# A change to a kernel

A Trainium2 kernel in Tile for eight cores. Each change is traced through the code before it is run; then its result is given, and at the end why.

## The inputs

From the reference program:

~~~python
D_MODEL = 1024
BATCH = 1
SEQ = 256
DEPTH = 2
HEAD_DIM = 64
N_GROUPS = 4
GROUP_WIDTH = D_MODEL // N_GROUPS
GROUP_HEADS = GROUP_WIDTH // HEAD_DIM
MIX_WIDTH = N_GROUPS * GROUP_WIDTH
IN_COLS = 9 * GROUP_WIDTH
MOBA_BLOCK = 256
MOBA_TOPK = 3
MOBA_QCHUNK = 16
DILATED_CFGS = ((128, 1), (512, 4), (2048, 16))
BAND = 128
CONV_WIDTH = 31
FFN_CONV_WIDTH = 3
D_FF = 2816
N_MEM = 256
ROPE_THETA = 10000.0
EPS = 1e-6
ATTN_SCALE = HEAD_DIM ** -0.5
kernel_name = 'hybrid_moba_dilated_conformer_block'
_drawn_inputs = setup_float32
def setup_float32(seed: int = 0) -> dict:
    key = jax.random.key(0)
    ks = jax.random.split(key, 24)
    f32 = jnp.float32
    def nrm(k, shape, scale):
        return jax.random.normal(k, shape, f32) * scale
    def gain(k, shape):
        return 1.0 + 0.02 * jax.random.normal(k, shape, f32)
    return {
        'x': nrm(ks[0], (BATCH, SEQ, D_MODEL), 1.0),
        'mem': nrm(ks[1], (BATCH, N_MEM, D_MODEL), 1.0),
        'norm_mix': gain(ks[2], (DEPTH, D_MODEL)),
        'w_in': nrm(ks[3], (DEPTH, D_MODEL, IN_COLS), D_MODEL ** -0.5),
        'q_norm_a': gain(ks[4], (DEPTH, HEAD_DIM)),
        'k_norm_a': gain(ks[5], (DEPTH, HEAD_DIM)),
        'q_norm_b': gain(ks[6], (DEPTH, HEAD_DIM)),
        'k_norm_b': gain(ks[7], (DEPTH, HEAD_DIM)),
        'q_norm_m': gain(ks[8], (DEPTH, HEAD_DIM)),
        'k_norm_m': gain(ks[9], (DEPTH, HEAD_DIM)),
        'mem_norm': gain(ks[10], (DEPTH, D_MODEL)),
        'w_mem_kv': nrm(ks[11], (DEPTH, D_MODEL, 2 * GROUP_WIDTH), D_MODEL ** -0.5),
        'conv_w': nrm(ks[12], (DEPTH, CONV_WIDTH, GROUP_WIDTH), CONV_WIDTH ** -0.5),
        'conv_b': nrm(ks[13], (DEPTH, GROUP_WIDTH), 0.02),
        'conv_ln_g': gain(ks[14], (DEPTH, GROUP_WIDTH)),
        'conv_ln_b': nrm(ks[15], (DEPTH, GROUP_WIDTH), 0.02),
        'w_conv_out': nrm(ks[16], (DEPTH, GROUP_WIDTH, GROUP_WIDTH), GROUP_WIDTH ** -0.5),
        'out_norm': gain(ks[17], (DEPTH, MIX_WIDTH)),
        'w_out': nrm(ks[18], (DEPTH, MIX_WIDTH, D_MODEL), MIX_WIDTH ** -0.5),
        'norm_ffn': gain(ks[19], (DEPTH, D_MODEL)),
        'w_up': nrm(ks[20], (DEPTH, D_MODEL, 2 * D_FF), D_MODEL ** -0.5),
        'ffn_conv_w': nrm(ks[21], (DEPTH, FFN_CONV_WIDTH, 2 * D_FF), FFN_CONV_WIDTH ** -0.5),
        'ffn_conv_b': nrm(ks[22], (DEPTH, 2 * D_FF), 0.02),
        'w_down': nrm(ks[23], (DEPTH, D_FF, D_MODEL), D_FF ** -0.5),
    }
def setup_float32(seed=0):
    import zlib
    import numpy as np
    out = dict(_drawn_inputs(seed))
    spreads = {}
    factors = {'q_norm_a': 7.508,
     'k_norm_a': 6.61,
     'q_norm_b': 7.186,
     'k_norm_b': 6.813,
     'q_norm_m': 5.41,
     'k_norm_m': 5.119,
     'mem_norm': 3.676,
     'conv_ln_g': 4.91,
     'conv_ln_b': 5.162,
     'out_norm': 2.747,
     'norm_ffn': 3.852,
     'ffn_conv_b': 3.697}
    for name, (base, spread) in spreads.items():
        noise = np.random.default_rng([zlib.crc32(name.encode()), seed]).standard_normal(out[name].shape)
        drawn = base * np.exp(spread * noise) if base else spread * noise
        out[name] = __import__('jax').numpy.asarray(drawn.astype(out[name].dtype))
    for name, factor in factors.items():
        out[name] = (out[name] * factor).astype(out[name].dtype)
    return out
def setup_inputs():
    return {k: jnp.asarray(v).astype(jnp.bfloat16) for k, v in setup_float32(0).items()}
~~~

## The kernel

This version passes the check below. Parts that the changes do not touch are left out, as marked.

~~~python
from contextlib import ExitStack
import numpy as np
import ml_dtypes
from concourse import mybir
import concourse.bass as bass
AF = mybir.ActivationFunctionType
ALU = mybir.AluOpType
AX = mybir.AxisListType
ET = mybir.EngineType
f32 = mybir.dt.float32
f16 = mybir.dt.float16
bf = mybir.dt.bfloat16
GROUPS = [list(range(8))]
EPS = 1e-6
NEG = -1e30
LNEXP = "natural_log_exp_and_others"
SILU = "silu_and_others"
GAINS = ("q_norm_a", "k_norm_a", "q_norm_b", "k_norm_b", "q_norm_m", "k_norm_m")
CLAMP = -43.0
DIAG = (16, 26)
def input_shard_spec():
    return {"mem": (None, ("core_a", "core_b", "hbm"), None)}
# ... lines 23 to 33 left out
    bias = []
# ... lines 35 to 44 left out
def kernel(tc, ins, outs):
    nc = tc.nc
    V, S, P, T, D = nc.vector, nc.scalar, nc.gpsimd, nc.tensor, nc.sync
# ... lines 48 to 59 left out
    def dma(out, in_, eng=None):
        i = (eng or D).dma_start(out=out, in_=in_)
        for g in gate[0] or ():
            tc.add_manual_dep(i.ins, g.ins.name, mybir.DependencyInfo(mybir.DependencyClass.Sync, mybir.DependencyReason.DATA), reason="order")
        return i
# ... lines 65 to 68 left out
    with tc.sbuf_pool(name="sb", bufs=1) as sb, tc.psum_pool(name="pp", bufs=1) as pp, \
            tc.manual_schedule(engines={ET.PE, ET.DVE, ET.Activation, ET.Pool}):
        cnt = [0]
        def ps(bank, shape, dt=f32):
            cnt[0] += 1
            n = int(np.prod(shape[1:]))
            t = pp.tile([128, 512 if dt == f32 else 1024], dt, name=f"bank{bank}_{cnt[0]}", tag=f"bank{bank}")
            v = t[0 : shape[0], 0:n]
            if len(shape) == 3:
                v = v.rearrange("p (a b) -> p a b", a=shape[1])
            elif len(shape) == 4:
                v = v.rearrange("p (a b c) -> p a b c", a=shape[1], b=shape[2])
            return v
        def st(shape, dt, name):
            cnt[0] += 1
            return sb.tile(shape, dt, name=f"{name}_{cnt[0]}")
        def sc(shape, dt, name, bufs=1):
            cnt[0] += 1
            return sb.tile(shape, dt, name=f"{name}_{cnt[0]}", tag=name, bufs=bufs)
        def bank_group():
            first = []
            def mm(out, lhsT, rhs, stop=False):
                i = T.matmul(out, lhsT, rhs, start=not first, stop=stop, skip_group_check=True)
                first.append(i)
                return i
            return mm
        def bc_mid(ap, k):
            return ap.unsqueeze(1).to_broadcast([ap.shape[0], k, ap.shape[1]])
        def bc_in(ap, n):
            return ap.unsqueeze(2).to_broadcast([ap.shape[0], ap.shape[1], n])
# ... lines 99 to 103 left out
        idh, cen0, cen1 = hcon[:, 0, :], hcon[:, 1, :], hcon[:, 2, :]
# ... lines 105 to 111 left out
        bias = st([128, 384], f32, "bias")
# ... lines 113 to 122 left out
        wdn = [st([128, 3, 1024], bf, f"wdn{l}") for l in range(2)]
        def load_self(l, parts=1, engs=(None, None)):
            n = 8 // parts
            for h in range(parts):
                for j in range(4):
                    src = (selfcol, selfcol + 256, memcol + 2048, selfcol + 512)[j]
                    dma(w4[l][:, n * h : n * h + n, 64 * j : 64 * j + 64],
                        ins["w_in"][l][128 * n * h : 128 * n * (h + 1), bass.ds(src, 64)].rearrange("(k p) c -> p k c", p=128), engs[h])
        def load_kv(l, js=range(2)):
            for j in js:
                dma(wkv[l][:, :, 64 * j : 64 * j + 64],
                    ins["w_mem_kv"][l][:, bass.ds(memcol + 256 * j, 64)].rearrange("(k p) c -> p k c", p=128))
        def load_conv(l, js=range(3), n=4):
            for j in js:
                if j == 2 and n == 4:
                    dma(wco[l][:], ins["w_conv_out"][l].rearrange("(k p) c -> p k c", p=128))
                    continue
                dma(wcv[l][:, n * j : n * j + n, :],
                    ins["w_in"][l][128 * n * j : 128 * n * (j + 1), 1536:2048].rearrange("(k p) c -> p k c", p=128))
        def load_out_conv(l):
            dma(woc[l][:], ins["w_out"][l][512:768, :].rearrange("(k p) c -> p k c", p=128))
        def load_out(l, part):
            w = ins["w_out"][l]
            if part == 0:
                dma(wo[l][0:64, 0:4, :], w[bass.ds(dyn * 64, 256), :].rearrange("(k p) c -> p k c", p=64))
            elif part == 1:
                dma(wo[l][:, 4:6, :], w[bass.ds(ndyn * 64, 256), :].rearrange("(k p) c -> p k c", p=128))
            else:
                dma(wo[l][64:128, 0:4, :], w[768:1024, :].rearrange("(k p) c -> p k c", p=64))
        def load_up(l, j, a=0, b=8):
            dma(wup[l][:, a:b, 352 * j : 352 * j + 352],
                ins["w_up"][l][128 * a : 128 * b, bass.ds(pid * 352 + 2816 * j, 352)].rearrange("(k p) c -> p k c", p=128))
        def load_fr():
            for gv, j in ((0, 0), (1, 0), (0, 1), (1, 1)):
                c = bass.ds(pid * 352 + 2816 * gv, 352)
                if j == 0:
                    dma(fr[3 * gv : 3 * gv + 3, :, :], ins["ffn_conv_w"][:, :, c].rearrange("l j c -> j l c"))
                else:
                    dma(fr[6 + gv : 7 + gv, :, :], ins["ffn_conv_b"][:, c].rearrange("(o l) c -> o l c", o=1))
        def load_down(l, parts=range(2)):
            if 0 in parts:
                dma(wdn[l][:, 0:2, :], ins["w_down"][l][bass.ds(pid * 352, 256), :].rearrange("(k p) c -> p k c", p=128))
            if 1 in parts:
                dma(wdn[l][0:96, 2, :], ins["w_down"][l][bass.ds(pid * 352 + 256, 96), :])
# ... lines 167 to 173 left out
        on = ins["out_norm"]
# ... lines 175 to 202 left out
        eps1, eps256 = eps[:, 0:1], eps[:, 1:2]
# ... lines 204 to 216 left out
        NP = 4
        KP = 8 // NP
# ... lines 219 to 228 left out
        def hview(key, i):
            t = hts[key][i]
            return t[:, :, 32:288] if key == "m" else t[:]
        def hk(key, k):
            return hview(key, k // KP)[:, k % KP, :]
        def warm(bank, n):
            p = ps(bank, [128, 4, 128])
            for _ in range(n):
                i = T.matmul(p, ones[:], bc_mid(ones[:], 4), start=True, stop=True)
            return i
        def rstd(out, src, bias_ap, scale=1.0):
            act(out, src, AF.Ln, bias=bias_ap, scale=scale)
            act(out, out, AF.Exp, scale=-0.5)
# ... lines 242 to 248 left out
        def scale_kv(l, eng):
            if eng is P:
                for h in range(2):
                    a = slice(4 * h, 4 * h + 4)
                    P.tensor_tensor(wks[l][:, a, :], wkv[l][:, a, :], bc_in(gmem[:, l, a], 128), ALU.mult)
            else:
                for k in range(8):
                    act(wks[l][:, k, :], wkv[l][:, k, :], AF.Copy, scale=gmem[:, l, k : k + 1])
# ... lines 257 to 262 left out
        def gather_mem():
            with tc.collective(replica_groups=GROUPS, shared_outs=[mhT[:]], sems=1) as cc:
                inc = cc.remote_dma_broadcast_einops(
                    mhT[:].rearrange("p k (R f) -> p k R f", R=8), mr[:], remote_sem=cc.sems[0], repeat="R p k f -> S p k R f")
                cc.wait_inc(cc.sems[0], inc, acquire=[mhT[:]])
        mcol0 = st([128, 2, 2], f32, "mcol0")
        def start_own():
            P.tensor_copy(idf[:], idb[:])
            p = ps(6, [128, 8, 32], bf)
            for k in range(8):
                T.transpose(p[:, k, :], xm[0:32, 128 * k : 128 * k + 128], idb[0:32, 0:32])
            S.copy(xT[:], p)
        def start_ms():
            V.tensor_scalar(mcol0[:, 1, :], ssx[:], 2.0 ** -18, None, ALU.mult)
            rstd(mcol0[:, 0, :], mcol0[:, 1, :], eps256)
        def start_msb():
            p = ps(4, [128, 256])
            for t in range(2):
                ids = st([128, 128], f16, f"ids{t}")
                V.tensor_scalar(ids[:], idb[:], mcol0[:, 0, t : t + 1], None, ALU.mult)
                T.matmul(p[:, 128 * t : 128 * t + 128], onesh[:], ids[:], start=True, stop=True)
            return p
        def end_msb(p):
            S.copy(msm[:, 1:9, 0:32], p.rearrange("p (a b) -> p a b", a=8))
# ... lines 287 to 291 left out
        def start_tabs():
            G = ps(7, [128, 4, 2, 64])
            for j in range(4):
                T.matmul(G[:, j, :, :], pick[:, j, :], gr[:], start=True, stop=True)
            def copies():
                S.copy(Gs[:], G)
                for l in range(2):
                    V.tensor_tensor(tabA[l][:, :, 2, :], bc_mid(Gs[:, 2, l, :], 2), bc_mid(Gs[:, 3, l, :], 2), ALU.mult)
            def tabs(l, G, ts=range(2)):
                eng = V if l == 0 else P
                sw = bass.AP(G.tensor, G.offset + 64 * l + 32, [list(G.ap[0]), [128, 2], [-32, 2], [1, 32]])
                for t in ts:
                    eng.tensor_tensor(tabA[l][:, t, 0:2, :], G[:, 0:2, l, :], bc_mid(csT[:, t, 0, :], 2), ALU.mult)
                    cs1 = csT[:, t, 1, :].rearrange("p (h d) -> p h d", h=2)
                    cs1 = cs1.unsqueeze(1).to_broadcast([128, 2, 2, 32])
                    eng.tensor_tensor(tabB[l][:, t, :, :].rearrange("p b (h d) -> p b h d", h=2), sw, cs1, ALU.mult)
            tabs_of.append(lambda l, ts=range(2): tabs(l, Gs[:], ts))
            copies()
        def start_cw():
            p = ps(4, [128, 2, 62], bf)
            for l in range(2):
                T.transpose(p[:, l, :], cw[:, l, :], idb[0:62, 0:62])
            V.tensor_copy(cvT[:, :, 22:84], p)
        def start_cva():
            p = ps(2, [128, 2, 14], bf)
            for l in range(2):
                T.transpose(p[:, l, :], cva[:, l, :], idb[0:14, 0:14])
            S.copy(cvT[:, :, 8:14], p[:, :, 8:14])
            act(cvT[:, :, 0:8], p[:, :, 0:8], AF.Copy, scale=1.0 / 16)
        def start_cvb():
            p = ps(0, [128, 2, 8], bf)
            for l in range(2):
                T.transpose(p[:, l, :], cvb[:, l, :], idb[0:8, 0:8])
            V.tensor_copy(cvT[:, :, 14:22], p)
        def start_fr():
            p2 = ps(1, [128, 2, 3, 8], bf)
            for l in range(2):
                for t in range(3):
                    w = min(128, 352 - 128 * t)
                    T.transpose(p2[0:w, l, t, :], fr[:, l, 128 * t : 128 * t + w], idb[0:8, 0:8])
            V.tensor_copy(fT[:, :, 0:2, :], p2[:, :, 0:2, :])
            return V.tensor_copy(fT[0:96, :, 2, :], p2[0:96, :, 2, :])
        dgc = [st([128, 2 * n, 128], f16, f"dgc{l}") for l, n in enumerate(DIAG)]
        def conv_diag(l, a, b, eng):
            eng.tensor_tensor(dgc[l][:, a:b, :], bc_mid(idb[:], b - a), bc_in(cvT[:, l, 22 + a : 22 + b], 128), ALU.mult)
        made = [0, 0]
        def diags(l, n):
            for _ in range(n):
                a, b = made[l], min(made[l] + 4, 2 * DIAG[l])
                if a < b:
                    conv_diag(l, a, b, P)
                made[l] = b
        def diags_v(l, n, eng=V):
            for _ in range(n):
                a, b = made[l], min(made[l] + 4, 2 * DIAG[l])
                for j in range(a, b):
                    if eng is S:
                        act(dgc[l][:, j, :], idb[:], AF.Copy, scale=cvT[:, l, 22 + j : 23 + j])
                        continue
                    V.tensor_scalar(dgc[l][:, j, :], idb[:], cvT[:, l, 22 + j : 23 + j], None, ALU.mult)
                made[l] = b
        for t in range(2):
            for k in range(8):
                T.transpose(xps[k % 2][:, k // 2, 128 * t : 128 * t + 128], xs[:, t, 128 * k : 128 * k + 128], idb[:])
            V.tensor_tensor_reduce(out=(junk, junk2)[t], in0=xs[:, t, :], in1=xs[:, t, :], scale=1.0, scalar=0.0,
                                   op0=ALU.mult, op1=ALU.add, accum_out=ssx[:, t : t + 1])
        gp0 = ps(7, [128, 2, 16], bf)
        for l in range(2):
            T.transpose(gp0[:, l, :], cvm[:, l, :], idb[0:16, 0:16])
        gmix = st([128, 2, 8], f32, "gmix")
        V.tensor_scalar(gmix[:], gp0[:, :, 0:8], 1.0 / 16, None, ALU.mult)
        gmem = st([128, 2, 8], f32, "gmem")
        V.tensor_copy(gmem[:], gp0[:, :, 8:16])
# ... lines 365 to 367 left out
        def x_out(k):
            V.tensor_scalar(hk("m", 2 * k), xps[0][:, k, :], gmix[:, 0, 2 * k : 2 * k + 1], None, ALU.mult)
            act(hk("m", 2 * k + 1), xps[1][:, k, :], AF.Copy, scale=gmix[:, 0, 2 * k + 1 : 2 * k + 2])
        x_out(0)
        raw = sc([128, 8, 32], bf, "rawm")
        V.tensor_copy(raw[:], xmT_p[:, :, 32:64])
        V.tensor_tensor(sq0[:], raw[:], raw[:], ALU.mult)
        warm(5, 2)
        mp0 = ps(5, [128, 32])
        for k in range(8):
            T.matmul(mp0, ones[:], sq0[:, k, :], start=(k == 0), stop=(k == 7))
        warm(3, 3)
        rm = st([128, 32], f32, "rm")
        x_out(1)
        rstd(rm[:], mp0, eps1)
        x_out(2)
        x_out(3)
# ... lines 385 to 394 left out
        C_FFN, C_ON, C_ONC, C_CB, C_LG, C_LB, C_CW = 0, 8, 14, 16, 18, 20, 22
        kmT = [st([64, 256], f16, f"kmT{l}") for l in range(2)]
        vmm = [None, None]
        def mem_steps(l, b0, b1):
            o = {}
            def proj_k():
                o["kt"] = ps(b0, [64, 2, 256])
                for k in range(8):
                    T.matmul(o["kt"][:, 0, :], wks[l][:, k, 0:64], mhT[:, k, :], start=(k == 0), stop=(k == 7))
            def proj_v():
                o["vp"] = ps(b1, [128, 2, 64])
                for t in range(2):
                    for k in range(8):
                        T.matmul(o["vp"][:, t, :], mhT[:, k, 128 * t : 128 * t + 128], wks[l][:, k, 64:128], start=(k == 0), stop=(k == 7))
            def squares():
                o["sq"] = sc([64, 256], bf, "ksq")
                act(o["sq"][:], o["kt"][:, 0, :], AF.Square)
            def sums():
                T.matmul(o["kt"][:, 1, :], ones[0:64, 0:64], o["sq"][:], start=True, stop=True)
            def stats():
                o["rs"] = sc([64, 256], f32, "krs")
                rstd(o["rs"][:], o["kt"][:, 1, :], eps1[0:64], 16.0)
            def copied():
                vmm[l] = sc([128, 2, 64], f16, "vm")
                S.copy(vmm[l][:], o["vp"])
            def scaled():
                V.tensor_tensor(kmT[l][:], o["kt"][:, 0, :], o["rs"][:], ALU.mult)
            return proj_k, proj_v, squares, sums, stats, copied, scaled
        def mix(l, x, extra=()):
            steps = list(extra)
            add = lambda t, f: steps.append((t, len(steps), f))
            o = {}
            def a_proj(t):
                if t == 0:
                    o["pq"] = [ps(2 + t, [128, 256]) for t in range(2)]
                for k in range(8):
                    T.matmul(o["pq"][t], hk("m", k)[:, 128 * t : 128 * t + 128], w4[l][:, k, :], start=(k == 0), stop=(k == 7))
            def a_ms():
                o["e"] = sc([128, 2], f32, "ae")
                if l == 0:
                    o["rv"] = mcol0[:, 0, :]
                    V.tensor_scalar(o["e"][:], mcol0[:, 1, :], EPS / 256, EPS, ALU.add, ALU.mult)
                else:
                    mc = sc([128, 2, 8], f32, "amc")
                    V.tensor_tensor(mc[:], msm[:, 1:9, 32:34].rearrange("p r a -> p a r"), bc_mid(own8, 2), ALU.mult)
                    mv = sc([128, 2, 2], f32, "amv")
                    V.tensor_reduce(mv[:], mc[:].rearrange("p a (t q) -> p a t q", t=2), AX.X, ALU.add)
                    V.tensor_scalar(o["e"][:], mv[:, 1, :], EPS / 256, EPS, ALU.add, ALU.mult)
                    o["rv"] = mv[:, 0, :]
            def a_ev(t):
                qf = o["qf", t] = sc([128, 4, 64], f16, f"qf{t}")
                S.copy(qf[:].rearrange("p a b -> p (a b)"), o["pq"][t])
                sq = o["sq", t] = sc([128, 3, 64], f32, f"asq{t}")
                act(sq[:], qf[:, 0:3, :], AF.Square)
            def a_rope(t):
                qf = o["qf", t]
                t1 = o["t1", t] = sc([128, 3, 64], f16, f"t1{t}")
                V.tensor_tensor(t1[:], qf[:, 0:3, :], tabA[l][:, t, :, :], ALU.mult)
                t2 = o["t2", t] = sc([128, 2, 64], f16, f"t2{t}")
                pa = qf[:, 0:2, :]
                swapped = bass.AP(pa.tensor, pa.offset + 32, [list(pa.ap[0]), [64, 2], [-32, 2], [1, 32]])
                V.tensor_tensor(t2[:].rearrange("p b (h d) -> p b h d", h=2), swapped,
                                tabB[l][:, t, :, :].rearrange("p b (h d) -> p b h d", h=2), ALU.mult)
            def a_red(t):
                ss = o["ss", t] = sc([128, 3], f32, f"ass{t}")
                V.tensor_reduce(ss[:], o["sq", t][:], AX.X, ALU.add)
                rstd(ss[:], ss[:], o["e"][:, t : t + 1], 1.0 / 64)
                V.tensor_tensor(o["t1", t][:, 0:2, :], o["t1", t][:, 0:2, :], o["t2", t][:], ALU.add)
            def a_qn(t):
                qn = o["qn", t] = sc([128, 3, 64], f16, f"qn{t}")
                V.tensor_tensor(qn[:], o["t1", t][:], bc_in(o["ss", t][:], 64), ALU.mult)
                o["tp", t] = ps(t, [64, 2, 128], f16)
                for j in range(2):
                    T.transpose(o["tp", t][:, j, :], qn[:, j, :], idh)
                if t == 0:
                    o["tm"] = ps(7, [64, 2, 128], f16)
                T.transpose(o["tm"][:, t, :], qn[:, 2, :], idh)
            def a_v():
                v = o["v"] = sc([128, 2, 128], f16, "v")
                for t in range(2):
                    dst = v[:, t, :].rearrange("p (a b) -> p a b", a=2)
                    src = bc_mid(o["qf", t][:, 3, :], 2)
                    if l == 0:
                        act(dst, src, AF.Copy, scale=o["rv"][:, t : t + 1])
                    else:
                        P.tensor_scalar(dst, src, o["rv"][:, t : t + 1], None, ALU.mult)
            def a_qkT(t):
                if t == 0:
                    o["qkT"] = sc([64, 2, 2, 128], f16, "qkT")
                    V.tensor_copy(o["qkT"][:, 0, :, :], o["tp", t])
                else:
                    V.tensor_copy(o["qkT"][:, 1, :, :], o["tp", t])
                    o["qmT"] = sc([64, 1, 128], f16, "qmT")
                    S.copy(o["qmT"][:], o["tm"][:, bass.ds(pid // 4, 1), :])
            def a_s0():
                for n, s in (("lg", [128, 384]), ("nm", [128, 3]), ("sm", [128, 3]), ("ars", [128, 3])):
                    o[n] = sc(s, f32, n)
                o["pr"] = sc([128, 640], f16, "pr")
                o["pT"] = sc([128, 5, 128], f16, "pT")
                o["lp", 0] = ps(2, [128, 128])
                T.matmul(o["lp", 0], o["qkT"][:, 0, 0, :], o["qkT"][:, 0, 1, :], start=True, stop=True)
            def a_s1():
                o["lp", 1] = ps(3, [128, 256])
                T.matmul(o["lp", 1].rearrange("p (a b) -> p a b", a=2), o["qkT"][:, 1, 0, :], o["qkT"][:, :, 1, :], start=True, stop=True)
            def a_s2():
                o["lp", 2] = ps(6, [128, 256])
                T.matmul(o["lp", 2], o["qmT"][:, 0, :], kmT[l][:], start=True, stop=True)
            RNG = ((0, 128), (128, 384), (384, 640))
            def a_max(i):
                a, b = RNG[i]
                lp = o["lp", i]
                if i < 2:
                    V.tensor_tensor_reduce(out=o["lg"][:, a:b], in0=lp, in1=bias[:, a:b], scale=-1.0, scalar=1e38,
                                           op0=ALU.add, op1=ALU.min, accum_out=o["nm"][:, i : i + 1])
                    act(o["pr"][:, a:b], o["lg"][:, a:b], AF.Exp, bias=o["nm"][:, i : i + 1], scale=-1.0, accum_out=o["sm"][:, i : i + 1])
                else:
                    o["nmi"] = V.tensor_reduce(o["nm"][:, 2:3], lp, AX.X, ALU.max, negate=True)
                    gate[0] = gate[0] if l == 0 else [o["nmi"]]
                    act(o["pr"][:, a:b], lp, AF.Exp, bias=o["nm"][:, 2:3], accum_out=o["sm"][:, 2:3])
            def a_pn(i):
                a, b = RNG[i]
                V.reciprocal(o["ars"][:, i : i + 1], o["sm"][:, i : i + 1])
                V.tensor_scalar(o["pr"][:, a:b], o["pr"][:, a:b], o["ars"][:, i : i + 1], None, ALU.mult)
                n = (b - a) // 128
                o["pt", i] = ps((0, 1, 7)[i], [128, n, 128], f16)
                for j in range(n):
                    T.transpose(o["pt", i][:, j, :], o["pr"][:, a + 128 * j : a + 128 * j + 128], idh)
            def a_pT(i):
                a, b = (0, 1, 3)[i], (1, 3, 5)[i]
                if i == 1:
                    V.tensor_copy(o["pT"][:, a:b, :], o["pt", i])
                else:
                    S.copy(o["pT"][:, a:b, :], o["pt", i])
            def a_pv(i):
                v, pT = o["v"], o["pT"]
                if i == 0:
                    o["po"] = ps(2, [128, 256])
                    T.matmul(o["po"][:, 0:128], v[:, 0, :], pT[:, 0, :], start=True, stop=True)
                elif i == 1:
                    T.matmul(o["po"][:, 128:256], v[:, 0, :], pT[:, 1, :], start=True, stop=False)
                    T.matmul(o["po"][:, 128:256], v[:, 1, :], pT[:, 2, :], start=False, stop=True)
                elif i == 3:
                    po = o["po"].rearrange("p (a b) -> p a b", a=8)
                    gate[0] = [S.copy(snd[:], po) if l == 0 else V.tensor_copy(snd[:], po)]
                else:
                    pm = ps(6, [128, 128])
                    for j in range(2):
                        T.matmul(pm[64:128, :], vmm[l][:, j, :], pT[:, 3 + j, :], start=(j == 0), stop=(j == 1), tile_position=(0, 64))
                    gate[0].append(S.copy(snd[64:128, bass.ds(dyn, 4), :], pm[64:128, :].rearrange("p (a b) -> p a b", a=4)))
            def a_send():
                rcv = o["rcv"] = sc([128, 8, 32], f16, "rcv")
                with tc.collective(replica_groups=GROUPS, shared_outs=[rcv[:]], sems=1) as cc:
                    inc = cc.remote_dma_broadcast_einops(rcv[:], snd[:], remote_sem=cc.sems[0], rearrange="R p S f -> S p R f")
                    cc.wait_inc(cc.sems[0], inc, acquire=[rcv[:]])
            def c_win(i):
                if i == 0:
                    o["win"] = sc([128, 8, 64], f16, "win")
                    o["rw"] = sc([128, 64], f16, "rw")
                    (V if l == 0 else P).tensor_copy(o["rw"][:].rearrange("p (a b) -> p a b", a=2), msm[:, bass.ds(pid, 2), 0:32])
                for q in range(i * NP // 2, (i + 1) * NP // 2):
                    (V if l == 0 or q >= 2 else P).tensor_tensor(o["win"][:, KP * q : KP * q + KP, :], hts["m"][q][:, :, bass.ds(pid * 32, 64)], bc_mid(o["rw"][:], KP), ALU.mult)
            def c_proj(i):
                if i == 0:
                    o["cp"] = ps(4, [128, 4, 64])
                    o["cmm"] = bank_group()
                for k in range(4 * i, 4 * i + 4):
                    for c in range(4):
                        o["cmm"](o["cp"][:, c, :], wcv[l][:, k, 128 * c : 128 * c + 128], o["win"][:, k, :], stop=(k == 7))
            def c_gate():
                g = o["g"] = sc([128, 2, 64], f32, "cg")
                V.tensor_scalar(g[:], o["cp"][:, 2:4, :], CLAMP, None, ALU.max)
            def sigmoid(g):
                first = act(g, g, AF.Exp, scale=-1.0)
                act(g, g, AF.Ln, bias=1.0)
                act(g, g, AF.Exp, scale=-1.0)
                return [first]
            def c_sig(i):
                g = o["g"][:]
                if i == 0:
                    act(g, g, AF.Exp, scale=-1.0)
                elif i == 1:
                    act(g, g, AF.Ln, bias=1.0)
                else:
                    act(g, g, AF.Exp, scale=-1.0)
            def c_u():
                u = o["u"] = sc([128, 2, 64], f16, "cu")
                V.tensor_tensor(u[:], o["cp"][:, 0:2, :], o["g"][:], ALU.mult)
                o["cz"] = ps(5, [128, 512])
                o["czmm"] = bank_group()
            def c_prod(h):
                j0, j1 = DIAG[l], 31
                if h == 0:
                    o["prod"] = sc([128, 2 * (j1 - j0), 32], f16, "prod")
                prod, ua = o["prod"], o["u"][:]
                for a, b in (((j0, (j0 + j1) // 2), ((j0 + j1) // 2, j1))[h],):
                    src = bass.AP(ua.tensor, ua.offset + 2 + a, [list(ua.ap[0]), [1, b - a], [64, 2], [1, 32]])
                    taps = cvT[:, l, C_CW + 2 * a : C_CW + 2 * b].rearrange("p (j t) -> p j t", t=2).unsqueeze(3).to_broadcast([128, b - a, 2, 32])
                    dst = prod[:, 2 * (a - j0) : 2 * (b - j0), :].rearrange("p (j t) r -> p j t r", t=2)
                    (V if l == 0 else P).tensor_tensor(dst, src, taps, ALU.mult)
            def c_diag(j0, j1):
                for j in range(j0, j1):
                    for t in range(2):
                        o["czmm"](z(32 * t, 1), dgc[l][:, 2 * j + t, :], o["u"][:, t, 2 + j : 34 + j], stop=(j == 30))
            def c_sum():
                for j in range(31 - DIAG[l]):
                    o["czmm"](o["cz"][:, 0:64], idh, o["prod"][:, 2 * j : 2 * j + 2, :], stop=(j == 30 - DIAG[l]))
            def z(a, n):
                r = o["cz"][:, a : a + 32 * n]
                return r.rearrange("p (t r) -> p t r", t=n) if n > 1 else r
            def c_y0():
                y = sc([128, 2, 32], f16, "cy")
                V.tensor_tensor(y[:], z(0, 2), bc_in(cvT[:, l, C_CB : C_CB + 2], 32), ALU.add)
                for a in range(2):
                    for b in range(2):
                        T.matmul(z(64, 2)[:, a, :], cen1 if a == b else cen0, y[:, b, :], start=(b == 0), stop=(b == 1))
            def c_y1():
                ysq = sc([128, 2, 32], bf, "cysq")
                act(ysq[:], z(64, 2), AF.Square)
                yg = o["yg"] = sc([128, 2, 32], f32, "cyg")
                V.tensor_tensor(yg[:], z(64, 2), bc_in(cvT[:, l, C_LG : C_LG + 2], 32), ALU.mult)
                o["ysq"] = ysq
            def c_vp():
                ysq = o["ysq"]
                vp = ps(0, [128, 32])
                for t in range(2):
                    T.matmul(vp, on256[:], ysq[:, t, :], start=(t == 0), stop=(t == 1))
                o["cr"] = sc([128, 32], f32, "crs")
                rstd(o["cr"][:], vp, eps1)
            def c_ln():
                y = o["y2"] = sc([128, 2, 32], f32, "cy2")
                e = o["e2"] = sc([128, 2, 32], f32, "ce2")
                V.tensor_tensor(y[:], o["yg"][:], bc_mid(o["cr"][:], 2), ALU.mult)
                for t in range(2):
                    V.tensor_scalar(e[:, t, :], y[:, t, :], cvT[:, l, C_LB + t : C_LB + t + 1], CLAMP, ALU.add, ALU.max)
                act(e[:], e[:], AF.Exp, scale=-1.0)
                act(e[:], e[:], AF.Ln, bias=1.0)
            def c_sg():
                y, e = o["y2"], o["e2"]
                V.tensor_tensor(y[:], y[:], bc_in(cvT[:, l, C_LB : C_LB + 2], 32), ALU.add)
                act(e[:], e[:], AF.Exp, scale=-1.0)
            def c_out():
                s = sc([128, 2, 32], f16, "cs")
                V.tensor_tensor(s[:], o["y2"][:], o["e2"][:], ALU.mult)
                for c in range(2):
                    for k in range(2):
                        T.matmul(z(160, 2)[:, c, :], wco[l][:, k, 128 * c : 128 * c + 128], s[:, k, :], start=(k == 0), stop=(k == 1))
            def c_cosq():
                osq = o["cosq"] = sc([128, 2, 32], bf, "cosq")
                act(osq[:], z(160, 2), AF.Square)
            def c_cog():
                og = o["cog"] = sc([128, 2, 32], f16, "cog")
                V.tensor_tensor(og[:], z(160, 2), bc_in(cvT[:, l, C_ONC : C_ONC + 2], 32), ALU.mult)
            def c_gp():
                gp = ps(1, [128, 32])
                for t in range(2):
                    T.matmul(gp, on256[:], o["cosq"][:, t, :], start=(t == 0), stop=(t == 1))
                o["cr2"] = sc([128, 32], f32, "crs2")
                rstd(o["cr2"][:], gp, eps1)
            def c_mm():
                cn = sc([128, 2, 32], f16, "cn")
                V.tensor_tensor(cn[:], o["cog"][:], bc_mid(o["cr2"][:], 2), ALU.mult)
                for h in range(2):
                    for c in range(2):
                        for d in range(4):
                            e = 4 * h + d
                            o["wmm"][h](o["wp"][h][:, d, :], woc[l][:, c, 128 * e : 128 * e + 128], cn[:, c, :], stop=(c == 1))
            def p_sq():
                rcv = o["rcv"]
                parts = [(slice(0, 128), slice(0, 4), rcv[:, bass.ds(dyn, 4), :])]
                nd = rcv[:, bass.ds(ndyn, 4), :].rearrange("p (i two) r -> p two i r", two=2)
                parts += [(slice(64 * h, 64 * h + 64), slice(4, 6), nd[64 * h : 64 * h + 64, h]) for h in range(2)]
                sq = sc([128, 6, 32], bf, "rsq")
# ... lines 667 to 676 left out
                o["gp"] = gp
            def p_rs():
                o["rs"] = sc([128, 2, 32], f32, "ors")
                act(o["rs"][:], o["gp"], AF.Ln, bias=eps1)
            def p_re():
                act(o["rs"][:], o["rs"][:], AF.Exp, scale=-0.5)
            def p_mx():
                rs, og = o["rs"], o["og"]
                mx = o["mx"] = sc([128, 6, 32], f16, "mx")
                V.tensor_tensor(mx[:, 0:4, :], og[:, 0:4, :], bc_mid(rs[:, 0, :], 4), ALU.mult)
                V.tensor_tensor(mx[:, 4:6, :], og[:, 4:6, :], bc_mid(rs[:, 1, :], 2), ALU.mult)
            def p_mm():
                o["wp"] = [ps(b, [128, 4, 32]) for b in (3, 4)]
                o["wmm"] = [bank_group() for _ in range(2)]
            def p_half(h, rs):
                    mx = o["mx"]
                    for r in rs:
                        for d in range(4):
                            e = 4 * h + d
                            o["wmm"][h](o["wp"][h][:, d, :], wo[l][:, r, 128 * e : 128 * e + 128], mx[:, r, :])
            both = [
                (0.0, lambda: a_proj(0)), (0.73, lambda: a_proj(1)), (1.35, lambda: a_ev(0)), (1.92, a_ms),
                (1.8, lambda: a_ev(1)), (1.9, lambda: a_rope(0)), (2.2, lambda: a_red(0)),
                (2.4, lambda: a_rope(1)), (2.45, lambda: a_red(1)), (2.5, lambda: a_qn(0)), (2.6, lambda: a_qn(1)), (2.61, lambda: a_qkT(0)), (2.62, a_s0),
                (2.9, lambda: a_qkT(1)),
            ]
            early = [
                (1.38, lambda: warm(5, 3)), (2.57, a_v), (2.8, lambda: a_max(0)), (2.82, lambda: c_win(0)), (2.83, lambda: c_win(1)), (3.8, a_s1),
                (3.95, lambda: c_proj(0)), (3.96, a_s2), (4.0, lambda: a_max(1)), (4.01, lambda: c_proj(1)),
                (4.02, lambda: a_pn(0)), (4.05, lambda: a_max(2)), (4.055, c_gate), (4.057, lambda: c_sig(0)), (4.06, lambda: a_pT(0)), (4.1, lambda: a_pn(1)),
                (4.22, lambda: c_sig(1)), (4.23, lambda: c_sig(2)), (4.24, lambda: a_pn(2)),
                (4.3, lambda: a_pT(1)), (4.31, lambda: a_pv(0)), (4.32, lambda: a_pT(2)), (4.33, lambda: a_pv(1)), (4.45, c_u),
                (4.455, lambda: c_prod(0)), (4.456, lambda: a_pv(3)), (4.457, lambda: c_diag(0, 4)), (4.458, lambda: a_pv(2)), (4.459, lambda: c_prod(1)), (4.46, lambda: c_diag(4, DIAG[0])),
                (4.8, a_send), (4.95, c_sum), (5.0, c_y0), (5.02, c_y1), (5.03, c_vp), (5.05, p_sq), (5.15, p_rs), (5.16, p_re), (5.4, c_ln), (5.41, c_sg), (5.5, p_mx),
                (5.7, p_mm), (5.71, lambda: p_half(0, range(6))), (5.75, c_out), (5.755, c_cosq), (5.76, lambda: p_half(1, range(6))), (5.8, c_cog), (7.25, c_gp), (7.26, lambda: warm(2, 2)), (7.5, c_mm),
            ]
            late = [
                (1.45, lambda: c_win(0)), (1.93, lambda: c_win(1)), (1.5, lambda: c_proj(0)), (1.94, lambda: c_proj(1)), (1.95, a_v),
                (2.49, lambda: warm(5, 2)), (2.51, c_gate), (2.511, lambda: c_sig(0)), (2.615, lambda: c_sig(1)), (2.616, lambda: c_sig(2)),
                (2.95, a_s1), (3.0, lambda: a_max(0)), (3.2, c_u), (3.205, lambda: c_prod(0)), (3.206, lambda: c_prod(1)), (3.4, a_s2), (3.5, lambda: a_max(1)), (3.6, lambda: a_max(2)),
                (3.86, lambda: c_diag(0, 12)), (3.9, lambda: a_pn(0)), (3.92, lambda: c_diag(12, 26)), (4.15, lambda: a_pT(0)),
                (4.4, lambda: a_pn(1)), (4.41, c_sum), (4.42, lambda: a_pn(2)), (4.43, lambda: a_pv(0)), (4.45, lambda: a_pT(1)), (4.46, lambda: a_pv(1)),
                (4.5, c_y0), (4.6, lambda: a_pT(2)),
                (4.705, lambda: a_pv(3)), (4.71, c_y1), (4.8, lambda: a_pv(2)), (4.85, a_send), (4.9, c_vp), (5.0, c_ln), (6.0, p_sq), (6.05, lambda: warm(2, 1)), (6.1, p_rs), (6.11, c_sg), (6.12, p_re),
                (6.15, c_out), (6.155, lambda: warm(2, 1)), (6.16, c_cosq), (6.2, p_mx), (6.25, c_cog), (6.3, p_mm), (6.305, c_gp), (6.31, lambda: p_half(0, range(6))),
                (6.8, lambda: p_half(1, range(6))), (7.3, c_mm),
            ]
            for t, f in both + (early if l == 0 else late):
                add(t, f)
            for _, _, f in sorted(steps, key=lambda s: (s[0], s[1])):
                f()
            return o["wp"], x
        def gather_outs(key):
            return [t[:] for t in hts[key]] + [(msm if key == "m" else msf)[:]]
        opened = []
        def all_gather(key, h, mo):
# ... lines 733 to 740 left out
            with stack:
# ... lines 742 to 749 left out
                for i in range(NP + 1):
                    cc.wait_inc(sems[i], inc[i], acquire=[outs_[i]])
        def residual(x, delta, g, key, *between):
            xn = sc([128, 8, 32], f32, "xn", 2)
            sq = sc([128, 8, 32], bf, "nsq")
            h = [sc([128, KP, 32], f16, "h", 2 * NP) for _ in range(NP)]
            for i in range(2):
                a = slice(4 * i, 4 * i + 4)
                V.tensor_tensor(xn[:, a, :], x[:, a, :], delta[i], ALU.add)
                for q in range(i * NP // 2, (i + 1) * NP // 2):
                    b = slice(KP * q, KP * q + KP)
                    V.tensor_tensor(h[q][:], xn[:, b, :], bc_in(g[:, b], 32), ALU.mult)
                act(sq[:, a, :], xn[:, a, :], AF.Square)
            if between:
                between[0]()
                between[1]()
            else:
                warm(5, 3)
            p = ps(6, [128, 32])
            for k in range(8):
                T.matmul(p, ones18[:], sq[:, k, :], start=(k == 0), stop=(k == 7))
            if between:
                between[2]()
            mo = sc([128, 34], f32, "mo", 2)
            act(mo[:, 0:32], p, AF.Ln, bias=eps256)
            gate[0] = [act(mo[:, 0:32], mo[:, 0:32], AF.Exp, scale=-0.5)]
            if key == "m":
                jk = sc([128, 2, 32], f32, "jk")
                for a, src in ((1, p), (0, mo[:, 0:32])):
                    gate[0].append(V.tensor_tensor_reduce(out=jk[:, a, :], in0=src, in1=own32, scale=1.0, scalar=0.0,
                                                          op0=ALU.mult, op1=ALU.add, accum_out=mo[:, 32 + a : 33 + a]))
            all_gather(key, h, mo)
            return xn[:]
        def prep_diag(l, t):
            w = min(128, 352 - 128 * t)
            src = fT[0:w, l, t, 3:6].unsqueeze(2).to_broadcast([w, 3, w])
            P.tensor_tensor(dg[l][0:w, :, 0:w], bc_mid(idb[0:w, 0:w], 3), src, ALU.mult)
        def ffn(l, in_up, in_wait, in_conv=lambda: None):
            W = [min(128, 352 - 128 * t) for t in range(3)]
            ups, cps, hs = {}, {}, {}
            def up(i, q):
                t, gv = divmod(i, 2)
                w = W[t]
                if q == 0:
                    ups[i] = ps({0: 0, 1: 1, 2: 2, 4: 3, 3: 0, 5: 1}[i], [128, 256])
                c0 = 352 * gv + 128 * t
                for k in range(KP * q, KP * q + KP):
                    m = T.matmul(ups[i][0:w, :], wup[l][:, k, c0 : c0 + w], hk("f", k), start=(k == 0), stop=(k == 7))
                return m
            def evac(i):
                w = W[i // 2]
                V.tensor_tensor(ub[i][0:w, 2:258], ups[i][0:w, :], msf[0:w, :], ALU.mult)
            def conv(i):
                t = i // 2
                w = W[t]
                cps[i] = ps(2, [128, 256])
                for j in range(3):
                    T.matmul(cps[i][0:w, :], dg[l][0:w, j, 0:w], ub[i][0:w, j : j + 256], start=(j == 0), stop=(j == 2))
            def silu(i):
                t = i // 2
                hs["a", t] = sc([128, 256], f16, f"fa{t}")
                act(hs["a", t][0 : W[t], :], hs["y", i][0 : W[t], :], AF.Silu)
            def gate_val(t):
                    i, w = 2 * t + 1, W[t]
                    hs[t] = sc([128, 256], bf, f"fh{t}")
                    V.scalar_tensor_tensor(hs[t][0:w, :], cps[i][0:w, :], fT[0:w, l, t, 7:8], hs["a", t][0:w, :], ALU.add, ALU.mult)
# ... lines 816 to 847 left out
            def glu(t):
                hs[t] = sc([128, 256], bf, f"fh{t}")
                V.tensor_tensor(hs[t][0 : W[t], :], hs["y", 2 * t + 1][0 : W[t], :], hs["a", t][0 : W[t], :], ALU.mult)
# ... lines 851 to 863 left out
            def whole(i):
                for q in range(NP):
                    up(i, q)
# ... lines 867 to 890 left out
            def down(t, b):
                w = W[t]
                for kk in range(2):
                    d0 = 128 * (2 * b + kk)
                    mms[b](acc[b][:, kk, :], wdn[l][0:w, t, d0 : d0 + 128], hs[t][0:w, :], stop=(t == 2))
# ... lines 896 to 904 left out
            part = [sc([128, 8, 8 // n, 32], bf, f"part{l}{i}") for i in range(n)]
            rcv = [sc([128, 8, 8 // n, 32], bf, f"prc{l}{i}") for i in range(n)]
            for group in (((1, 0), (1, 1), (2, 0)), ((2, 1),), ((1, 2), (2, 2)), ((1, 3), (2, 3))):
                for t, b in group:
# ... lines 909 to 917 left out
            stack = ExitStack()
            cc = stack.enter_context(tc.collective(replica_groups=GROUPS, shared_outs=[t[:] for t in rcv] + more, sems=n + len(more)))
            inc = []
            for i in range(n):
                inc.append(cc.remote_dma_broadcast_einops(rcv[i][:], part[i][:], remote_sem=cc.sems[i], rearrange="R p S k f -> S p R k f"))
            for i in range(n):
                cc.wait_inc(cc.sems[i], inc[i], acquire=[rcv[i][:]])
            if l == 0:
                opened.append((stack, cc, cc.sems[n:]))
            else:
                stack.close()
            in_wait()
            return rcv
        def summed(rcv):
            out = []
            for i in range(2):
                p = ps(i, [128, 4, 32])
                mm = bank_group()
                for b in range(2):
                    for r in range(8):
                        mm(p[:, 2 * b : 2 * b + 2, :], idb[:], rcv[2 * i + b][:, r, :, :], stop=(r == 7))
                out.append(p)
            return out
        msb = []
        mk, mv, mq, mu, mt, mc, ms_ = mem_steps(0, 6, 5)
        dg = [None, None]
        def diag(l):
            dg[l] = st([128, 3, 128], bf, f"dg{l}")
            prep_diag(l, 2)
        extra = [
            (0.55, 22, lambda: diags(0, 12)),
            (1.95, 0, lambda: msb.append(start_msb())),
            (2.46, 4, mk),
            (2.56, 2, lambda: end_msb(msb[0])),
            (2.565, 6, mq),
            (2.63, 6, mu),
            (2.64, 6, mt),
            (3.0, 5, mv),
            (3.82, 8, ms_),
            (3.9, 7, mc),
            (4.47, 9, start_cvb),
            (5.035, 9, start_cva),
# ... lines 960 to 966 left out
            (5.45, 12, start_own),
            (5.81, 20, lambda: diags_v(1, 1)),
            (7.8, 15, lambda: diags(1, 2)),
        ]
        wp, x = mix(0, xT[:], extra)
        x = residual(x, wp, cvT[:, 0, C_FFN : C_FFN + 8], "f")
        def in_up0():
            load_down(0)
            load_kv(1)
            load_self(1)
            load_conv(1, (0,))
        start_fr()
        diag(0)
        diags(1, 1)
        diags_v(1, 3)
        mk, mv, mq, mu, mt, mc, ms_ = mem_steps(1, 4, 6)
        def mem_in_wait():
            warm(3, 2)
            diags_v(1, 1, S)
            diags_v(1, 1)
        def mq_v():
            mq()
            diags_v(1, 1)
        rcv = ffn(0, in_up0, mem_in_wait, lambda: scale_kv(1, P))
        load_conv(1, (2,), 2)
        x = residual(x, summed(rcv), gmix[:, 1, :], "m", mk, mq_v, mu)
        mt()
        ms_()
        load_conv(1, (3,), 2)
        load_conv(1, (2,))
        load_out_conv(1)
        diags(1, 1)
        load_out(1, 0)
        load_out(1, 1)
        load_out(1, 2)
        def half_up():
            load_up(1, 0, 0, 4)
        def rest_up():
            load_up(1, 0, 4, 8)
            load_up(1, 1)
        wp, x = mix(1, x, [(1.49, 0, mv), (2.91, 0, mc), (6.05, 3, lambda: diag(1)), (3.65, 20, half_up), (4.86, 0, rest_up)])
        x = residual(x, wp, cvT[:, 1, C_FFN : C_FFN + 8], "f")
        tot = []
        def turn_x():
            for i in range(4):
                p = ps(i, [128, 2, 128])
                h = slice(32 * i, 32 * i + 32)
                for b in range(2):
                    T.matmul(p[h, b, :], x[:, 2 * i + b, :], idf[:], start=(b == 0), stop=False, skip_group_check=True, tile_position=(0, 32 * i))
                tot.append(p)
        rcv = ffn(1, lambda: load_down(1), turn_x)
        full = [xs[32 * i : 32 * i + 32, :, :].rearrange("p a (b c) -> p (a b) c", c=256) for i in range(4)]
        xo = st([128, 2, 128], bf, "xo")
        for i in range(4):
            s2 = sc([128, 4, 2, 32], bf, f"s2{i}")
            V.tensor_tensor(s2[:], rcv[i][:, 0:4, :, :], rcv[i][:, 4:8, :, :], ALU.add)
            n = 4
            if i:
# ... lines 1025 to 1042 left out
~~~

## The check

Each version is built for the chip and then run in the instruction-level simulator with its race detector on. The run must end, and the outputs must be finite and agree with the reference within bounds. A version can fail by a data race, a semaphore race, a deadlock, NaN or inf, wrong values, a read of memory that it has not written, or a refusal by the build. The simulator fills memory that was never written with NaN and refuses most reads of bytes that still belong to an earlier tile. Tile gives a tile its slot at its first write; tiles of one tag take their slots in the order in which the code first writes them, while other ready work may be reordered; a deadlock over slots is found when the kernel is built. The race detector takes semaphore waits and drains, with what follows from them, as order. Queue order serves between TensorE's matmuls and transposes, except in the row-tile case below; on another engine it does not order a compute instruction's write after an earlier compute instruction's read, whatever the distance. It also counts as data races, when nothing orders them, two engines on one PSUM bank and 32-partition quadrant, reads included; two matmuls from different row tiles of one tiling mode into one bank and quadrant; and two Pool instructions in which different Q7 cores both read or both write the same 16 partitions, the cores being counted from each operand's start partition. A wait on an engine's compute instruction covers its earlier compute instructions. Most reads of SBUF or PSUM bytes last written under another tensor's name are refused, padding included.

## Change 1, to the kernel above

~~~diff
--- before.py
+++ after.py
@@ -413,21 +413,25 @@
                 T.matmul(o["kt"][:, 1, :], ones[0:64, 0:64], o["sq"][:], start=True, stop=True)
             def stats():
                 o["rs"] = sc([64, 256], f32, "krs")
-                rstd(o["rs"][:], o["kt"][:, 1, :], eps1[0:64], 16.0)
+                act(o["rs"][:], o["kt"][:, 1, :], AF.Ln, bias=eps1[0:64], scale=16.0)
+                if l == 0:
+                    stats2()
+            def stats2():
+                act(o["rs"][:], o["rs"][:], AF.Exp, scale=-0.5)
             def copied():
                 vmm[l] = sc([128, 2, 64], f16, "vm")
                 S.copy(vmm[l][:], o["vp"])
             def scaled():
                 V.tensor_tensor(kmT[l][:], o["kt"][:, 0, :], o["rs"][:], ALU.mult)
-            return proj_k, proj_v, squares, sums, stats, copied, scaled
+            return proj_k, proj_v, squares, sums, stats, copied, scaled, stats2
         def mix(l, x, extra=()):
             steps = list(extra)
             add = lambda t, f: steps.append((t, len(steps), f))
             o = {}
-            def a_proj(t):
-                if t == 0:
+            def a_proj(t, ks=range(8)):
+                if t == 0 and 0 in ks:
                     o["pq"] = [ps(2 + t, [128, 256]) for t in range(2)]
-                for k in range(8):
+                for k in ks:
                     T.matmul(o["pq"][t], hk("m", k)[:, 128 * t : 128 * t + 128], w4[l][:, k, :], start=(k == 0), stop=(k == 7))
             def a_ms():
                 o["e"] = sc([128, 2], f32, "ae")
@@ -595,9 +599,11 @@
                 for j in range(j0, j1):
                     for t in range(2):
                         o["czmm"](z(32 * t, 1), dgc[l][:, 2 * j + t, :], o["u"][:, t, 2 + j : 34 + j], stop=(j == 30))
-            def c_sum():
-                for j in range(31 - DIAG[l]):
-                    o["czmm"](o["cz"][:, 0:64], idh, o["prod"][:, 2 * j : 2 * j + 2, :], stop=(j == 30 - DIAG[l]))
+            def c_sum(h=(0, 1)):
+                n = 31 - DIAG[l]
+                m = (DIAG[l] + 31) // 2 - DIAG[l]
+                for j in range(0 if 0 in h else m, n if 1 in h else m):
+                    o["czmm"](o["cz"][:, 0:64], idh, o["prod"][:, 2 * j : 2 * j + 2, :], stop=(j == n - 1))
             def z(a, n):
                 r = o["cz"][:, a : a + 32 * n]
                 return r.rearrange("p (t r) -> p t r", t=n) if n > 1 else r
@@ -695,7 +701,7 @@
                             e = 4 * h + d
                             o["wmm"][h](o["wp"][h][:, d, :], wo[l][:, r, 128 * e : 128 * e + 128], mx[:, r, :])
             both = [
-                (0.0, lambda: a_proj(0)), (0.73, lambda: a_proj(1)), (1.35, lambda: a_ev(0)), (1.92, a_ms),
+                (0.0, lambda: a_proj(0, range(4))), (0.02, lambda: a_proj(0, range(4, 8))), (0.73, lambda: a_proj(1)), (1.35, lambda: a_ev(0)), (1.92, a_ms),
                 (1.8, lambda: a_ev(1)), (1.9, lambda: a_rope(0)), (2.2, lambda: a_red(0)),
                 (2.4, lambda: a_rope(1)), (2.45, lambda: a_red(1)), (2.5, lambda: a_qn(0)), (2.6, lambda: a_qn(1)), (2.61, lambda: a_qkT(0)), (2.62, a_s0),
                 (2.9, lambda: a_qkT(1)),
@@ -707,12 +713,12 @@
                 (4.22, lambda: c_sig(1)), (4.23, lambda: c_sig(2)), (4.24, lambda: a_pn(2)),
                 (4.3, lambda: a_pT(1)), (4.31, lambda: a_pv(0)), (4.32, lambda: a_pT(2)), (4.33, lambda: a_pv(1)), (4.45, c_u),
                 (4.455, lambda: c_prod(0)), (4.456, lambda: a_pv(3)), (4.457, lambda: c_diag(0, 4)), (4.458, lambda: a_pv(2)), (4.459, lambda: c_prod(1)), (4.46, lambda: c_diag(4, DIAG[0])),
-                (4.8, a_send), (4.95, c_sum), (5.0, c_y0), (5.02, c_y1), (5.03, c_vp), (5.05, p_sq), (5.15, p_rs), (5.16, p_re), (5.4, c_ln), (5.41, c_sg), (5.5, p_mx),
-                (5.7, p_mm), (5.71, lambda: p_half(0, range(6))), (5.75, c_out), (5.755, c_cosq), (5.76, lambda: p_half(1, range(6))), (5.8, c_cog), (7.25, c_gp), (7.26, lambda: warm(2, 2)), (7.5, c_mm),
+                (4.461, lambda: c_sum((0,))), (4.8, a_send), (4.95, lambda: c_sum((1,))), (5.0, c_y0), (5.02, c_y1), (5.03, c_vp), (5.05, p_sq), (5.15, p_rs), (5.16, p_re), (5.4, c_ln), (5.41, c_sg), (5.5, p_mx),
+                (5.7, p_mm), (5.71, lambda: p_half(0, range(6))), (5.75, c_out), (5.755, c_cosq), (5.76, lambda: p_half(1, range(4))), (5.8, c_cog), (5.81, c_gp), (5.82, lambda: p_half(1, (4, 5))), (7.26, lambda: warm(2, 2)), (7.5, c_mm),
             ]
             late = [
                 (1.45, lambda: c_win(0)), (1.93, lambda: c_win(1)), (1.5, lambda: c_proj(0)), (1.94, lambda: c_proj(1)), (1.95, a_v),
-                (2.49, lambda: warm(5, 2)), (2.51, c_gate), (2.511, lambda: c_sig(0)), (2.615, lambda: c_sig(1)), (2.616, lambda: c_sig(2)),
+                (2.49, lambda: warm(0, 2)), (2.51, c_gate), (2.511, lambda: c_sig(0)), (2.615, lambda: c_sig(1)), (2.616, lambda: c_sig(2)),
                 (2.95, a_s1), (3.0, lambda: a_max(0)), (3.2, c_u), (3.205, lambda: c_prod(0)), (3.206, lambda: c_prod(1)), (3.4, a_s2), (3.5, lambda: a_max(1)), (3.6, lambda: a_max(2)),
                 (3.86, lambda: c_diag(0, 12)), (3.9, lambda: a_pn(0)), (3.92, lambda: c_diag(12, 26)), (4.15, lambda: a_pT(0)),
                 (4.4, lambda: a_pn(1)), (4.41, c_sum), (4.42, lambda: a_pn(2)), (4.43, lambda: a_pv(0)), (4.45, lambda: a_pT(1)), (4.46, lambda: a_pv(1)),
@@ -939,7 +945,7 @@
                 out.append(p)
             return out
         msb = []
-        mk, mv, mq, mu, mt, mc, ms_ = mem_steps(0, 6, 5)
+        mk, mv, mq, mu, mt, mc, ms_, mt2 = mem_steps(0, 6, 5)
         dg = [None, None]
         def diag(l):
             dg[l] = st([128, 3, 128], bf, f"dg{l}")
@@ -979,7 +985,7 @@
         diag(0)
         diags(1, 1)
         diags_v(1, 3)
-        mk, mv, mq, mu, mt, mc, ms_ = mem_steps(1, 4, 6)
+        mk, mv, mq, mu, mt, mc, ms_, mt2 = mem_steps(1, 5, 6)
         def mem_in_wait():
             warm(3, 2)
             diags_v(1, 1, S)
@@ -989,9 +995,7 @@
             diags_v(1, 1)
         rcv = ffn(0, in_up0, mem_in_wait, lambda: scale_kv(1, P))
         load_conv(1, (2,), 2)
-        x = residual(x, summed(rcv), gmix[:, 1, :], "m", mk, mq_v, mu)
-        mt()
-        ms_()
+        x = residual(x, summed(rcv), gmix[:, 1, :], "m", mk, mq_v, lambda: None)
         load_conv(1, (3,), 2)
         load_conv(1, (2,))
         load_out_conv(1)
@@ -1004,7 +1008,7 @@
         def rest_up():
             load_up(1, 0, 4, 8)
             load_up(1, 1)
-        wp, x = mix(1, x, [(1.49, 0, mv), (2.91, 0, mc), (6.05, 3, lambda: diag(1)), (3.65, 20, half_up), (4.86, 0, rest_up)])
+        wp, x = mix(1, x, [(0.01, 0, mu), (0.03, 0, mt), (1.36, 0, mt2), (2.625, 0, ms_), (1.49, 0, mv), (2.91, 0, mc), (6.05, 3, lambda: diag(1)), (3.65, 20, half_up), (4.86, 0, rest_up)])
         x = residual(x, wp, cvT[:, 1, C_FFN : C_FFN + 8], "f")
         tot = []
         def turn_x():
~~~

### Trace

1. Hunks in order.
 - `stats` loses the `Exp` half of `rstd`. The new `stats2` does it on `krs`, and `stats` calls it only when `l == 0`. The return tuple grows to eight.
 - `a_proj` takes `ks` and allocates banks 2 and 3 only when `t == 0 and 0 in ks`.
 - `c_sum` takes `h` and splits the range of `prod` taps (bank 5).
 - `both` runs `a_proj(0)` as two steps, at 0.0 and 0.02.
 - `early` runs `c_sum` in two steps, moves `c_gp` (bank 1) from 7.25 to 5.81, and splits `p_half(1, ...)` (bank 4) around it.
 - `late` replaces `warm(5, 2)` by `warm(0, 2)`.
 - Both `mem_steps` unpackings take `mt2`. Layer 1 uses banks 5 and 6 instead of 4 and 6.
 - `residual` gets `lambda: None` as its third callback. `mt()` and `ms_()` after it disappear.
 - Layer 1's extras gain `mu` 0.01, `mt` 0.03, `mt2` 1.36 and `ms_` 2.625.

2. `stats`/`stats2`. Is `stats2` bound when `stats` runs? `stats` runs only after `mem_steps` has returned, so the closure is filled. For l=0, `Ln` with `bias=eps1[0:64], scale=16.0` and then `Exp` with scale -0.5 are exactly the old `rstd`. For l=1 the same pair is split, with `mt2` at 1.36. Both calls write `o["rs"]`, one tile of tag `krs`. The read-after-write on ACT is a dependency that Tile tracks and gives a semaphore. The return has eight names: `proj_k, proj_v, squares, sums, stats, copied, scaled, stats2`. Both left sides have eight, in that order.

3. `a_proj` split. Trip one, `ks=range(4)`: 0 is in `ks`, so `o["pq"]` is made; k=0 starts, and k=1..3 accumulate into bank 2. Trip two, `range(4, 8)`: no new allocation; k=4..7 accumulate and k=7 stops. `a_proj(1)` uses the default range on `o["pq"][1]`, bank 3. In layer 1, `mu` at 0.01 falls between the halves. Can its `start=True` clear bank 2's bits? Its output is `o["kt"][:, 1, :]`, in bank 5. The zero region is one bank on the written quadrants, as the Trainium skill's PSUM page says, so bank 2 keeps its bits. Layer 0 has no extra printed between 0.0 and 0.02.

4. `c_sum` in layer 0. DIAG[0]=16, n=15, m=47//2-16=7. `h=(0,)` gives range(0, 7); `h=(1,)` gives range(7, 15), with stop at 14. `c_prod(0)` covers taps a=16..22, prod rows 0..13, which is j=0..6: exactly the first range. `c_prod(1)` covers 23..30, j=7..14. Both are written at 4.455 and 4.459, before 4.461, so no row is read unwritten. Layer 1 keeps the default: n=5, m=57//2-26=2, range(0, 5) as before.

5. Does the moved `c_sum((0,))` disturb the group in bank 5? `czmm` is one `bank_group`; its first matmul came from `c_diag(0, 4)`. `c_diag(4, 16)` at 4.46 precedes 4.461, so every later matmul has start False and columns 0..63 accumulate. `c_y0` at 5.0 reads after the second half at 4.95. The sum is complete.

6. `c_gp` at 5.81. It reads `o["cosq"]`, written at 5.755 by `c_cosq`. It writes bank 1, `ps(1, [128, 32])`. The earlier printed user of bank 1 is `o["pt", 1]`, read by `a_pT(1)` at 4.3; the later one is `start_fr`, after `mix`. Some extras and `p_sq` are partly left out; any bank 1 tile there is not visible. Ties at 5.81: `diags_v` has index 20 and `c_gp` a larger one, so no lambdas are compared. The `diags_v` step works on DVE without PSUM.

7. Split of `p_half(1, ...)`. `o["wmm"][1]` first fires at r=0, d=0 with start; d=1..3 find clear bits and overwrite. r=1..3 accumulate. `c_gp`'s starts hit bank 1, not bank 4. Then r=4 and 5 accumulate, and `c_mm` at 7.5 adds the conv part. All six rows are counted once: range(4) plus (4, 5). `o["cr2"]` stays live until `c_mm` reads it.

8. Layer 1 `kt` in bank 5. It is first written by `mk` in `residual`; its last reader is `ms_` at 2.625, far later than before. Would any bank 5 tile be first written between, which could be a cycle on the in-order queue? `residual` takes the `between` branch, so its `warm(5, 3)` is not issued. `warm(5, 3)` at 1.38 is in `early` only. `warm(5, 2)` at 2.49 in `late` would have been the cycle: PE waiting for a release that needs `ms_`. It is now bank 0. `o["cz"]` is made at 3.2 and first written at 3.86. Remaining printed users before 2.625 are banks 2, 3 (`pq`), 4 (`c_proj`), 6 (`mv`, `p`), 0, 1 and 7 (`a_qn`). `all_gather` is partly left out. Nothing printed conflicts.

9. Is bank 5 free at `mk`? The `ffn` accumulators are partly left out, but their results go into `part` before the send, and `mk` follows `summed(rcv)`. A tile still there would have its readers earlier in program order, so only a wait arises.

10. `warm(0, 2)` at 2.49. Bank 0's earlier tile is `summed`'s first p, whose reader is the add `x + delta[0]` in `residual`, long before. Its next is `o["tp", 0]`, written at 2.5 by `a_qn(0)`: PE after PE in one queue. Both halves `j` of the tp tile are written before `a_qkT(0)`. The warm result is never read.

11. Order inside `kt`. `mq_v` has ACT square `kt[:, 0, :]` into `ksq`; `mu` needs `ksq`, so PE's write to bank 5 follows ACT's read. `mt` (ACT) reads after `mu`. `ms_` (DVE) reads `kt[:, 0, :]` and `rs`, thus after `mt2`, thus after `mt`'s bank read. No two engines meet in bank 5. `mu`'s `start=True` clears bits, not data, so `kt[:, 0, :]` survives; its eight-step accumulation is over.

12. Consumers. `kmT[1]` is written at 2.625; `a_s2` reads it at 3.4. Bank 6: residual's `p` is read before `mix`, `vp` is written at 1.49 and copied at 2.91, and `a_s2` takes the bank at 3.4. `krs` and `ksq` of layer 0 had their last reads in layer 0's `mix`. `gate[0]` is set by `residual`'s activations and DVE reductions, none of them moved.

13. Weighing: no fault found. The riskiest new access is `ms_` reading bank 5 at 2.625, after several steps of other work. It is closed by `(2.49, lambda: warm(0, 2))` together with `o["cz"]` first being written only at 3.86. What remains is the left-out part of `all_gather` and of the extras. The forecast is a pass.

Verdict before the run: it passes the check (chance of passing: 89 in 100).

### Result

The version passed the check.

## Why change 1 passed

A near version deadlocked:

~~~text
concourse.bass_interp.DeadlockException: Deadlock detected!
Tile bank4_229_1174 (needed by I-1175, InstMatmult from kernel.py::91) is waiting for a slot of tag 'bank4' of pool 'pp' (bufs=1); all of that tag's slots are held by bank4_216_1079.
If the tiles on a line above must be live at the same time, raise bufs= for their tag or give some of them another tag.
Core 0, ins I-1176, InstMatmult from kernel.py::91 deadlocked waiting for instruction I-1175, InstMatmult from kernel.py::91 to start in instruction I-1176
Core 0, ins I-1177, InstMatmult from kernel.py::91 deadlocked waiting for instruction I-1176, InstMatmult from kernel.py::91 to start in instruction I-1177
[cut]
~~~

From that version to this one:

~~~diff
--- before.py
+++ after.py
@@ -719,5 +719,5 @@
             late = [
                 (1.45, lambda: c_win(0)), (1.93, lambda: c_win(1)), (1.5, lambda: c_proj(0)), (1.94, lambda: c_proj(1)), (1.95, a_v),
-                (2.49, lambda: warm(5, 2)), (2.51, c_gate), (2.511, lambda: c_sig(0)), (2.615, lambda: c_sig(1)), (2.616, lambda: c_sig(2)),
+                (2.49, lambda: warm(0, 2)), (2.51, c_gate), (2.511, lambda: c_sig(0)), (2.615, lambda: c_sig(1)), (2.616, lambda: c_sig(2)),
                 (2.95, a_s1), (3.0, lambda: a_max(0)), (3.2, c_u), (3.205, lambda: c_prod(0)), (3.206, lambda: c_prod(1)), (3.4, a_s2), (3.5, lambda: a_max(1)), (3.6, lambda: a_max(2)),
                 (3.86, lambda: c_diag(0, 12)), (3.9, lambda: a_pn(0)), (3.92, lambda: c_diag(12, 26)), (4.15, lambda: a_pT(0)),
@@ -986,5 +986,5 @@
         diags(1, 1)
         diags_v(1, 3)
-        mk, mv, mq, mu, mt, mc, ms_, mt2 = mem_steps(1, 4, 6)
+        mk, mv, mq, mu, mt, mc, ms_, mt2 = mem_steps(1, 5, 6)
         def mem_in_wait():
             warm(3, 2)
~~~

The easiest place to break is layer 1's `kt` tile. The change moves its last reader, `ms_`, from just after `residual` to 2.625 inside `mix`, so its PSUM bank stays held through the early steps. Under the manual schedule TensorE and VectorE keep the written order, and each bank tag has one slot.

The near version kept `mem_steps(1, 4, 6)`. `c_proj` at 1.5 takes `ps(4, [128, 4, 64])` before `ms_` frees bank 4. On VectorE, `c_gate` at 2.51 reads `cp` and stands before `ms_`, so `c_proj` waits for `ms_`, and `ms_` waits behind `c_gate`. The message fits: tag 'bank4', held by bank4_216_1079 (`kt`), is wanted by I-1175, a matmul of `bank_group`'s `mm` (the first of `c_proj`). The counts in the two names, 216 and 229, are 13 apart, and the printed code makes 13 tiles after `kt`, up to and including `cp`. That bank 4 has one slot and that it is held comes from the message; that a slot is released only after all accesses to its tile is how Tile works.

`mem_steps(1, 5, 6)` removes that. `warm(0, 2)` is then needed: `warm(5, 2)` at 2.49 would wait for bank 5 ahead of `a_qn`'s transposes, which `a_qkT(0)` at 2.61 needs before `ms_` (not run). `cz` first takes bank 5 at 3.86. In the kernel before the change, `mt()` and `ms_()` before `mix` freed bank 4 in time.

On a chip. No chip run of this version is shown, and a pass in the simulator leaves that open.

The trace in hindsight. The forecast was right. Step 8 decided it, asking which tile takes `kt`'s bank before `ms_` at 2.625 and naming `warm(0, 2)`. Its cycle is incomplete: "PE waiting for a release that needs `ms_`" omits the return path, `a_qkT(0)` at 2.61 on VectorE, behind the blocked TensorE queue. It also did not say that leaving bank 4 was itself necessary, which the near run shows. Its list of users omits `a_s0` at 2.62, in bank 2, which is harmless. No number in the steps is false. Step 6 gives a wrong reason for the tie: the sort key holds only the time and the index, so lambdas are never compared, whatever the indices. Step 12 names only `residual` as setting `gate[0]`; `a_max(2)`, `a_pv(3)` and `a_pv(2)` set or extend it too, and they did not move either. Step 9 rested on the left-out part of `ffn`, step 6 on that of `p_sq` and the extras, and step 8 on that of `all_gather`; the pass settles those doubts for the check.

To carry over. When the last reader of a single-slot PSUM tile is moved later under a manual schedule, list every tile of that bank first written before the reader, and check whether the reader's in-order engine stands behind work that needs it.
